# A change to a kernel

A Trainium2 kernel in raw Bass. Each change is traced through the code before it is run; then its result is given, and at the end why.

## The inputs

From the reference program:

~~~python
D_MODEL = 1024
BATCH = 1
SEQ = 128
DEPTH = 1
DEC_BATCH = 1
DEC_SEQ = 512
PAST_LEN = 128
GRID_W = 64
HEAD_DIM = 64
N_Q_HEADS = 8
N_KV_HEADS = 2
GQA_GROUP = N_Q_HEADS // N_KV_HEADS
D_ATTN = N_Q_HEADS * HEAD_DIM
D_KV = N_KV_HEADS * HEAD_DIM
RWKV_HEAD = 64
N_RWKV_HEADS = 8
D_RWKV = N_RWKV_HEADS * RWKV_HEAD
DECAY_LORA = 32
AAA_LORA = 32
GATE_LORA = 96
D_RWKV_IN = 3 * D_RWKV + 2 * DECAY_LORA + 2 * AAA_LORA + GATE_LORA
D_IN = D_ATTN + 2 * D_KV + D_RWKV_IN
D_MIX = D_ATTN + D_RWKV
RWKV_SPLITS = [D_RWKV, 2 * D_RWKV, 3 * D_RWKV, 3 * D_RWKV + 2 * DECAY_LORA, 3 * D_RWKV + 2 * DECAY_LORA + 2 * AAA_LORA]
N_GROUPS = 4
EXPERTS_PER_GROUP = 4
N_EXPERTS = N_GROUPS * EXPERTS_PER_GROUP
TOP_K_FINE = 2
D_EXPERT = 512
Q_BLOCK = 128
ROPE_THETA = 10000.0
NORM_EPS = 1e-6
GN_EPS = 64e-5
DECAY_SCALE = 0.6065306597
kernel_name = 'hymba_gqa_rwkv7_hmoe_diffusion_step'
~~~

The reference program's inputs, by name, type and shape:

~~~text
x_prompt: float32 [1, 128, 1024]
x_sample: float32 [1, 512, 1024]
cache_k: float32 [1, 1, 128, 2, 64]
cache_v: float32 [1, 1, 128, 2, 64]
state_rwkv: float32 [1, 1, 2, 8, 64, 64]
c: float32 [1, 1024]
c_ctx: float32 [1024]
w_mod: float32 [1, 1024, 6144]
b_mod: float32 [1, 6144]
norm1_g: float32 [1, 1024]
norm2_g: float32 [1, 1024]
w_in: float32 [1, 1024, 2528]
mu_shift: float32 [1, 2, 1760]
q_norm_g: float32 [1, 64]
k_norm_g: float32 [1, 64]
w0: float32 [1, 2, 512]
w_lora_up: float32 [1, 2, 32, 512]
a0: float32 [1, 2, 512]
a_lora_up: float32 [1, 2, 32, 512]
g_lora_up: float32 [1, 96, 512]
k_k: float32 [1, 512]
k_a: float32 [1, 512]
r_k: float32 [1, 8, 64]
ln_x_g: float32 [1, 512]
ln_x_b: float32 [1, 512]
w_out: float32 [1, 1024, 1024]
router_c: float32 [1, 1024, 4]
router_c_b: float32 [1, 4]
router_f: float32 [1, 1024, 16]
router_f_b: float32 [1, 16]
exp_gate: float32 [1, 16, 1024, 512]
exp_up: float32 [1, 16, 1024, 512]
exp_down: float32 [1, 16, 512, 1024]
~~~

## The kernel

This version passes the check below. Parts that the changes do not touch are left out, as marked.

~~~python
from contextlib import ExitStack
import numpy as np
import concourse.bass as bass
from concourse import mybir
F32 = mybir.dt.float32
I32 = mybir.dt.int32
ACT = mybir.ActivationFunctionType
ALU = mybir.AluOpType
AX = mybir.AxisListType
P = 128
D = 1024
KT = D // P
T_CTX, T_LAT = 128, 512
T = T_CTX + T_LAT
NTT = T // P
# ... lines 16 to 21 left out
D_RWKV = 512
NC4 = D_RWKV // P
# ... lines 24 to 26 left out
C = 64
NCH = T // C
DS = 0.6065306597
NG, EPG, NE = 4, 4, 16
FE = 512
# ... lines 32 to 37 stand in the diff
SPARE_ROW = NE * T
EPS = 1e-6
GN_EPS = 64e-5
GRID_W = 64
BIG = 3.0e38
_CONST = {}
def _const_cols():
    at = 0
    for name, n in (("ident", P), ("sel", 2 * P), ("istack", C), ("upto", 2 * P), ("blockones", P),
                    ("spare", P), ("eye32", 32), ("eye16", 256),
                    ("rope_c", 4 * HD), ("rope_s", 4 * HD), ("nsel", 40), ("bsel", NTT * P),
                    ("ones", P), ("stricttri", P), ("prio", 4), ("tile_iota", NE), ("expert_row", NE),
                    ("tie", NE), ("rank_of", NE), ("cap_rows", NE), ("out_row", NE), ("gain_rows", 1)):
# ... lines 51 to 61 stand in the diff
    q = np.arange(P)
    half, pos = q // C, q % C
    put("ident", np.eye(P))
    put("istack", pos[:, None] == np.arange(C)[None])
# ... lines 66 to 71 left out
    s, t = pos[:, None], np.arange(C)[None]
    later = np.stack([(t > s), (t < s)], 1).astype(np.float32)
    incl = np.stack([(t >= s), (t <= s)], 1).astype(np.float32)
    cross = (s // 32 != t // 32).astype(np.float32)[:, None]
# ... lines 76 to 81 stand in the diff
    inv = (10000.0 ** (-np.arange(0, hh, 2, dtype=np.float32) / hh)).astype(np.float32)
    tok = np.arange(T_LAT)
    rc = np.zeros((T_LAT, HD), np.float32)
    rs = np.zeros((T_LAT, HD), np.float32)
# ... lines 86 to 108 left out
class Chain:
    def __init__(self, eng, sem):
        self.eng, self.sem, self.n = eng, sem, 0
    def __call__(self, ins):
        self.n += 1
        ins.then_inc(self.sem, 1)
        self.eng.wait_ge(self.sem, self.n)
def build(nc, x_prompt, x_sample, cache_k, cache_v, state_rwkv, c, c_ctx, w_mod, b_mod, norm1_g, norm2_g, w_in,
# ... lines 117 to 120 left out
    with ctx:
        phase_sems = []
        def sem(name):
            one = nc.alloc_semaphore(name)
            phase_sems.append(one)
            return one
        top = [0]
        arena = ctx.enter_context(nc.sbuf_tensor("arena", [P, 53000], F32))
        ps = ctx.enter_context(nc.psum_tensor("ps", [P, 8, 512], F32))
        def view(at, *shape):
            n = int(np.prod(shape))
            assert at + n <= 53000, (at, n)
            v = arena[:, at:at + n]
            if len(shape) == 1:
                return v
            names = "abcdef"[:len(shape)]
            return v.rearrange("p (%s) -> p %s" % (" ".join(names), " ".join(names)), **dict(zip(names, shape)))
# ... lines 138 to 149 left out
        ident, istack, ones, blockones = cst("ident"), cst("istack"), cst("ones"), cst("blockones")
        stricttri = cst("stricttri")
        eye32 = cst("eye32")
        mask_s = view(_CONST["bsel"][0], 2, 2, 2 * C)
# ... lines 154 to 161 left out
        LORA_AT = top[0]
# ... lines 163 to 171 left out
        wsel = take(2, NTT)
        slot_f = take(2, NTT)
        COND_AT = top[0]
        cond32 = take(KT, 35)
        vcache = take(P)
        back_i = ctx.enter_context(nc.sbuf_tensor("back_i", [P, 2 * NTT], I32))
# ... lines 178 to 180 left out
        CB = top[0]
        rws = view(CB, NET, T)
        qk = view(CB + NET * T, NTT, D_ATTN + D_KV)
        vv = view(CB + NET * T + NTT * (D_ATTN + D_KV), NTT, D_KV)
        R = CB + NET * T + NTT * D_QKV
# ... lines 186 to 192 stand in the diff
        xs = view(at, NTT, D); at += NTT * D
        shift1 = view(at, 2, D); gain1 = view(at + 2 * D, 2, D); at += 4 * D
        ring = view(at, 3, KT, 512); at += 3 * KT * 512
        hT = view(at, KT, T); at += KT * T
# ... lines 197 to 204 left out
        z_set, z_done = sem("ztile_set"), nc.alloc_semaphore("zero_done")
        ZERO_BEHIND = {6: range(0, 7), 7: (7,), 8: (8,), 9: (9,), 10: (10,)}
        ZERO_LATE = range(11, NE)
        def zero_region(sp, e, ztile):
            sp.dma_start(xg_d[e * T:(e + 1) * T, :].rearrange("(p b) (h n) -> p (b h) n", p=P, n=512),
                         ztile.unsqueeze(1).to_broadcast([P, 2 * NTT, 512])).then_inc(z_done, 16)
# ... lines 211 to 222 left out
        def chunk_of(what):
            kind, j = what
# ... lines 225 to 251 left out
        at = max(at, MIX_SUMS_END)
# ... lines 253 to 264 left out
        sq = qn
# ... lines 266 to 302 left out
        with nc.Block() as block:
            @block.sync
            def _(sp):
                for n, (what, slot) in enumerate(order1):
                    src, w = chunk_of(what)
                    if held_by[what]:
                        kind, j = held_by[what]
# ... lines 310 to 317 left out
                    sp.dma_start(ring[:, slot, :, 0:w], src).then_inc(ld_ring[slot], 16)
# ... lines 319 to 325 left out
                    if n == 5:
                        sp.dma_start(const[:, EARLY_CONST:], consts[:, EARLY_CONST:NCONST]).then_inc(ld_const2, 16)
# ... lines 328 to 331 left out
                for g in range(2):
                    sp.wait_ge(row_ok, g + 1)
                    for cc in range(2):
                        sp.dma_start(mod_d[cc, 2048 * g:2048 * (g + 1)].rearrange("(j n) -> j n", n=512),
                                     mrow2[4 * cc:4 * cc + 4, g, :]).then_inc(st_row[g], 16)
# ... lines 337 to 339 left out
            def _(pool):
                pool.memset(cond32, 0.0).then_inc(cond_zero, 1)
                pool.memset(raw, 0.0).then_inc(raw_zero, 1)
                pool.memset(ztile, 0.0).then_inc(z_set, 1)
                pool.wait_ge(h_ok, 1)
                for dst, src in small:
                    pool.dma_start(dst, src, allow_slow_non_contiguous=True).then_inc(ld_small, 16)
                for z in range(2):
                    pool.dma_start(lora_w[64 * z:64 * z + 32, :], w_lora_up[0, z]).then_inc(ld_small, 16)
                    pool.dma_start(lora_w[64 * z + 32:64 * z + 33, :], w0[0, z].unsqueeze(0)).then_inc(ld_small, 16)
                    for g in range(2):
                        pool.dma_start(lora_a[64 * g + 32 * z:64 * g + 32 * z + 32, :], a_lora_up[0, z]).then_inc(ld_small, 16)
                for g in range(2):
                    for cc in range(2):
                        pool.dma_start(brow2[4 * cc:4 * cc + 4, g, :], b_mod[0, 2048 * (1 + g):2048 * (2 + g)].rearrange(
                            "(j n) -> j n", n=512)).then_inc(ld_brow[g], 16)
                pool.wait_ge(h_ok, NTT)
                pool.memset(g2row[0:8, :], 1.0).then_inc(g2_ones, 1)
                pool.wait_ge(g2_ones, 1)
                for cc in range(2):
                    pool.dma_start(g2row[4 * cc:4 * cc + 2, :], norm2_g[0].rearrange("(j n) -> j n", n=512)).then_inc(ld_g2, 16)
# ... lines 361 to 457 left out
            def _(dve):
# ... lines 459 to 549 left out
                for n, e in enumerate(E_ORDER):
# ... lines 551 to 553 left out
                    for k, off in ((0, 0), (1, 2)):
                        for (a, b), base in (((0, T_CTX), 0), ((T_CTX, T), T_CTX + 1)):
                            ins = dve.scalar_tensor_tensor(o[:, a:b], r_[:, base + off:base + off + b - a],
# ... lines 557 to 585 left out
            def _(pe):
# ... lines 587 to 599 left out
                def h_turn(tt):
                    pe.wait_ge(h_ok, tt + 1)
                    if tt >= 2:
                        pe.wait_ge(hT_ok, tt - 1)
                    b = 2 * (tt % 2)
                    for k in range(KT):
                        mm = pe.transpose(ps[:, b + k // 4, (k % 4) * P:(k % 4 + 1) * P], htmp[:, tt % 2, k * P:(k + 1) * P], ident)
                    mm.then_inc(hT_mm, 1)
# ... lines 608 to 701 left out
        at = CHM + 8 * NC4 * T
# ... lines 703 to 708 left out
        zrow = view(53000 - 512, 512)
# ... lines 710 to 792 left out
        first_mm, first_out, ld_mask = sem("first_diag_mm"), sem("first_diag_ok"), sem("ld_mask")
        ROUND = ((0, 1, 2), (3, 4))
        PV = 6
        with nc.Block() as block:
            @block.sync
            def _(sp):
                sp.wait_ge(z_again, 1)
# ... lines 800 to 807 stand in the diff
                for u in range(2):
# ... lines 809 to 815 stand in the diff
                def bonus_sums(c4):
                    pe.wait_ge(rk_ok, c4 + 1)
                    if c4:
# ... lines 819 to 945 left out
            def _(act):
# ... lines 947 to 954 left out
                def key_factors(c4):
                    act.wait_ge(siga_ok, 2 * c4 + 2)
                    for z in range(2):
                        act.activation(part(z, K_, c4), part(z, B_, c4), ACT.Identity, bias=ka1v[:, c4:c4 + 1],
                                       scale=kav[:, c4:c4 + 1]).then_inc(kf_ok, 1)
                def exps(n, p):
# ... lines 961 to 964 left out
                    last = C - 1 if z == 0 else 0
# ... lines 966 to 1138 left out
            def _(pool):
                nc.clear_and_free_semaphores(phase_sems)
# ... lines 1141 to 1224 left out
        with nc.Block() as block:
# ... lines 1226 to 1255 left out
            def _(pool):
                for s in range(STEPS):
                    if s >= 2:
                        pool.wait_ge(y_mm, s - 1)
                    u = UV[s % 2]
                    if s:
                        pool.wait_ge(u_zero, 2 * s)
                    for w in range(2):
                        for jh in range(2):
                            c_ = chunk_at(w ^ jh, s)
                            heads = rows(vt, c_ % 2)[:, c_ // 2].rearrange("q p j n -> q (p j) n")
                            pool.tensor_copy(rows(u, 1 - w)[:, w, jh::2], heads[:, jh::2]).then_inc(ld_v[s % 2], 1)
                            pool.wait_ge(ld_v[s % 2], 4 * (s // 2) + 2 * w + jh + 1)
                    for w in range(2):
                        if s or w:
                            pool.wait_ge(u_zero, 2 * s + w)
                        pool.memset(rows(u, w)[:, w], 0.0).then_inc(u_zero, 1)
                    if s == 0:
                        pool.wait_ge(u_zero, 2)
                        pool.memset(states[0], 0.0).then_inc(zeroed, 1)
                        pool.wait_ge(zeroed, 1)
            @block.tensor
            def _(pe):
# ... lines 1279 to 1289 left out
                def inner(s):
# ... lines 1291 to 1294 left out
                    for p in range(2):
                        for j in range(NC4):
                            h = p * NC4 + j
                            for z in range(2):
                                X = (T1 if z == 0 else T2)[g % 2]
# ... lines 1300 to 1583 left out
        XS = 53000 - NTT * D
        xs2 = view(XS, NTT, D)
        gate2 = view(XS - 2 * D, 2, D)
        RING, PIECE = XS - 2 * D - 9 * KT * FE, KT * FE
# ... lines 1588 to 1591 left out
        wg = [view(RING + j * PIECE, KT, FE) for j in (1, 7, 5)]
        wu = [view(RING + j * PIECE, KT, FE) for j in (2, 3, 6)]
        wd = [view(RING + j * PIECE, 4, D) for j in (8, 4, 0)]
        assert CB + HALF + 4 * D <= RING + PIECE and CB + 2 * HALF <= RING + PIECE and RING + 3 * PIECE <= CHM
        assert CHM + 2 * KT * 512 <= RING + 6 * PIECE and CHM + (NCH + 4) * CHUNK + HALF <= RING + 8 * PIECE
        ld_g, ld_u, ld_d = ([sem(f"{n}_{u}") for u in range(3)] for n in ("ld_gate_w", "ld_up_w", "ld_down_w"))
        ld_xg, y_st = [sem("ld_xg_0"), sem("ld_xg_1")], sem("y_stored")
# ... lines 1599 to 1608 left out
        xg = [view(P, D), view(CB + D, D)]
        SEGS = [[] for _ in range(NR)]
        FIRST_ROUND, LAST_ROUND = [], []
# ... lines 1612 to 1628 left out
        def small_view(*shape):
            v = view(lv[0], *shape)
            lv[0] += int(np.prod(shape))
            assert lv[0] <= LORA_AT + 4 * D_RWKV
            return v
        gmean, gvar = small_view(NCH * NC4), small_view(NCH * NC4)
        logits = small_view(NTT, NG + NE)
        mxc, m2c, gsum, m1f, m2f, e2 = (small_view(NTT) for _ in range(6))
# ... lines 1637 to 1645 left out
        sq, sq2 = small_view(NE, NE), small_view(NE, NE)
        plan_f, over_f = small_view(2, NE), small_view(1 + 2 * NOV)
        back_f, limit_f = small_view(2, NTT), small_view(2, NTT)
# ... lines 1649 to 1661 left out
        with nc.Block() as block:
# ... lines 1663 to 1685 left out
            def _(pool):
                for b, (t0, t1) in enumerate(BATCHES):
                    pool.wait_ge(slot_ok, b + 1)
                    for tt in range(t0, t1):
                        for r in range(2):
                            pool.indirect_dma_start(
                                out=xg_d, out_offset=bass.IndirectOffsetOnAxis(ap=slot_i[:, r * NTT + tt:r * NTT + tt + 1], axis=0),
                                in_=h2[tt], in_offset=None).then_inc(scattered[b], 16)
# ... lines 1694 to 1755 left out
            def _(pe):
# ... lines 1757 to 1802 left out
                def route_logits(tt):
                    cc = 0 if tt == 0 else 1
# ... lines 1805 to 1860 left out
            def _(dve):
# ... lines 1862 to 1893 left out
                def routing_weights():
                    dve.wait_ge(ld_cols, 64)
                    for cc in range(2):
                        ins = dve.tensor_tensor(shift_w[:, cc], router, mod_cols[:, 1, cc].unsqueeze(2).to_broadcast([P, KT, NG + NE]), ALU.mult)
                    ins.then_inc(rw_ok, 1)
                    for cc in range(2):
                        ins = dve.tensor_tensor(route_w[:, cc], router, mod_cols[:, 0, cc].unsqueeze(2).to_broadcast([P, KT, NG + NE]), ALU.mult)
                    ins.then_inc(rw_ok, 1)
                def base_row():
                    dve.wait_ge(base_mm, 1)
                    both = ps[:, 1, 160:160 + 2 * KT * (NG + NE)].rearrange("p (c k n) -> p c n k", c=2, k=KT)
                    for cc in range(2):
                        ins = dve.tensor_reduce(base[:, cc], both[:, cc], AX.X, ALU.add)
                    ch(ins)
                    ch(dve.tensor_tensor(base, base, rbias.unsqueeze(1).to_broadcast([P, 2, NG + NE]), ALU.add))
                def residual(tt, halves=(0, 1)):
                    cc = 0 if tt == 0 else 1
# ... lines 1911 to 1914 left out
                    for half in halves:
                        cols = slice(512 * half, 512 * half + 512)
                        dve.wait_ge(mix_mm, 2 * tt + 1 + half)
                        ch(dve.tensor_tensor(h2[tt][:, cols], ps[:, b + half, :], gate1[:, cc, cols], ALU.mult))
                        ins = dve.tensor_tensor(xs2[:, tt, cols], xs2[:, tt, cols], h2[tt][:, cols], ALU.add)
                        if half or tt == NTT - 1:
                            ins.then_inc(x2_ok if half else x2a_ok, 1)
                def scale_of(tt):
# ... lines 1923 to 1927 left out
                    dve.tensor_scalar(ssq[:, tt:tt + 1], ssq[:, tt:tt + 1], 1.0 / D, EPS, ALU.mult, ALU.add).then_inc(v2_ok, 1)
# ... lines 1929 to 1933 left out
                def normed(tt):
                    cc = 0 if tt == 0 else 1
                    ch(dve.scalar_tensor_tensor(h2[tt], xs2[:, tt, :], rstd[:, tt:tt + 1], gain2[:, cc, :], ALU.mult, ALU.mult))
                    dve.tensor_tensor(h2[tt], h2[tt], shift2[:, cc, :], ALU.add).then_inc(h2_ok, 1)
# ... lines 1938 to 1944 left out
                def choose(b, t0, t1):
                    n, ts = t1 - t0, slice(t0, t1)
                    dve.wait_ge(lg_mm, t1)
                    for tt in range(t0, t1):
                        ins = dve.scalar_tensor_tensor(logits[:, tt], ps[:, (0, 0, 1, 1, 0)[tt], tt * 32:tt * 32 + NG + NE], rstd[:, tt:tt + 1],
# ... lines 1950 to 1961 left out
                    dve.tensor_tensor(e2[:, ts], m2f[:, ts], m1f[:, ts], ALU.subtract).then_inc(d2_ok, 1)
                    for r, hot in ((0, hot1), (1, hot2)):
                        ins = dve.tensor_tensor(E12[:, r, ts].rearrange("p t (g e) -> p t g e", g=NG),
# ... lines 1965 to 1967 left out
                def place_rows(b, t0, t1):
                    n, ts = t1 - t0, slice(t0, t1)
                    dve.wait_ge(rank_mm, b + 1)
                    at, bank = rank_at(b), ps[:, 4 + b % 2]
# ... lines 1972 to 2035 left out
        yo, hid, xgT, sg, hidT = view(CB, D), view(CB + 2 * D, FE), view(P + D, KT, P), view(P + 2 * D, FE), view(LORA_AT + 4 * D_RWKV, 4, P)
        assert CB + 2 * D + FE <= RING and P + 2 * D + FE <= _CONST["prio"][0] and lv[0] <= LORA_AT + 4 * D_RWKV
        (xgT_mm, xgT_ok, g6_mm, u6_mm, sg_ok, hsg_ok, hid_ok, hT6_mm, hT6_ok, y6_mm, yo_a, yo_v) = (sem(n) for n in (
# ... lines 2039 to 2049 stand in the diff
            w = 64 if SEGS[r][0][3] == 2 else 32
            return [(QROWS * c, w, n) for n, c0, _, nq in SEGS[r] for c in range(c0, c0 + nq, w // QROWS)]
        def n_over(eng):
            return eng.value_load(over_i[0:1, 0:1], min_val=0, max_val=NOV)
        with nc.Block() as block:
# ... lines 2055 to 2060 stand in the diff
                sp.dma_start(wd[2], down_of(e)).then_inc(ld_d[2], 16)
                order = sorted((3 * FIRST_ROUND[n] + (0, 1, 5)[k], n, k) for n in range(3, NE) for k in range(3))
                for _, n, k in order:
                    r = LAST_ROUND[n - 3]
                    e = expert_at(sp, n)
                    if k == 0:
                        sp.wait_ge(g6_mm, r + 1)
                        sp.dma_start(wg[n % 3], gate_of(e)).then_inc(ld_g[n % 3], 16)
                    elif k == 1:
                        sp.wait_ge(u6_mm, r + 1)
                        sp.dma_start(wu[n % 3], up_of(e)).then_inc(ld_u[n % 3], 16)
# ... lines 2072 to 2084 stand in the diff
                            sp.wait_ge(o_gm, j + 1)
                            sp.dma_start(wg[OSLOT], gate_of(e)).then_inc(o_gate, 16)
                            sp.wait_ge(o_um, j + 1)
# ... lines 2088 to 2093 stand in the diff
                    pe.wait_ge(ld_xg[r % 2], rows_landed(r))
                    for k in range(KT):
                        mm = pe.transpose(ps[:, XT0 + k // 4, (k % 4) * P:(k % 4 + 1) * P], xg[r % 2][:, k::KT], ident)
                    mm.then_inc(xgT_mm, 1)
                def gate_up(r):
                    pe.wait_ge(xgT_ok, r + 1)
                    for w, b, landed_, done in ((wg, GA, ld_g, g6_mm), (wu, UP, ld_u, u6_mm)):
# ... lines 2101 to 2103 left out
                        for k in range(KT):
                            for c, m, n in tiles_of(r):
                                mm = pe.matmul(ps[c:c + m, b, :], xgT[:, k, c:c + m], w[n % 3][:, k, :], start=(k == 0), stop=(k == KT - 1))
                        mm.then_inc(done, 1)
                def h_turn(r):
                    pe.wait_ge(hid_ok, r + 1)
# ... lines 2110 to 2115 stand in the diff
                            pe.wait_ge(ld_d[n % 3], 16 * (n // 3 + 1))
                    pe.wait_ge(hT6_ok, r + 1)
                    if r:
                        pe.wait_ge(yo_a, r)
                        pe.wait_ge(yo_v, r)
                    for half in range(2):
                        for k in range(4):
                            for c, m, n in tiles_of(r):
                                mm = pe.matmul(ps[c:c + m, Y0 + half, :], hidT[:, k, c:c + m], wd[n % 3][:, k, half * 512:(half + 1) * 512],
                                               start=(k == 0), stop=(k == 3))
                    mm.then_inc(y6_mm, 1)
                x_turn(0)
                gate_up(0)
                x_turn(1)
                h_turn(0)
                for r in range(1, NR):
# ... lines 2132 to 2149 stand in the diff
                            mm.then_inc(o_xt, 1)
                            pe.wait_ge(o_xo, j + 1)
                            pe.wait_ge(o_gate, j * 16 + 16)
                            for k in range(KT):
                                mm = pe.matmul(ps[:, GA, :], xgT[:, k, :], wg[OSLOT][:, k, :], start=(k == 0), stop=(k == KT - 1))
                            mm.then_inc(o_gm, 1)
                            pe.wait_ge(o_up, j * 16 + 16)
                            for k in range(KT):
                                mm = pe.matmul(ps[:, UP, :], xgT[:, k, :], wu[OSLOT][:, k, :], start=(k == 0), stop=(k == KT - 1))
                            mm.then_inc(o_um, 1)
                            pe.wait_ge(o_hid, j + 1)
                            for k in range(4):
                                mm = pe.transpose(ps[:, HT, k * P:(k + 1) * P], hid[:, k::4], ident)
                            mm.then_inc(o_ht, 1)
                            pe.wait_ge(o_ho, j + 1)
                            pe.wait_ge(o_down, j * 16 + 16)
                            for half in range(2):
                                for k in range(4):
# ... lines 2168 to 2173 stand in the diff
                    act.wait_ge(g6_mm, r + 1)
                    act.activation(sg, ps[:, GA, :], ACT.Sigmoid).then_inc(sg_ok, 1)
# ... lines 2176 to 2184 stand in the diff
                        act.wait_ge(y_st, 16 * r)
                    act.activation(yo[:, 0:512], ps[:, Y0, :], ACT.Copy).then_inc(yo_a, 1)
                    act.wait_ge(yo_a, r + 1)
                    act.wait_ge(yo_v, r + 1)
                    act.dma_start(yg_d[r * P:(r + 1) * P, :], yo).then_inc(y_st, 16)
# ... lines 2190 to 2194 left out
                h_out(0)
                for r in range(1, NR):
                    sigmoid(r)
                    if r + 1 < NR:
# ... lines 2199 to 2211 stand in the diff
                            act.dma_start(xg[0], xg_d[bass.ds(row, P), :]).then_inc(o_rows, 16)
                            act.wait_ge(o_xt, j + 1)
                            act.activation(xgT, ps[:, XT0:XT0 + 2, :].rearrange("p b (k t) -> p (b k) t", t=P), ACT.Copy).then_inc(o_xo, 1)
                            act.wait_ge(o_gm, j + 2)
                            act.activation(sg, ps[:, GA, :], ACT.Sigmoid).then_inc(o_sg, 1)
                            act.wait_ge(o_ht, j + 1)
# ... lines 2218 to 2227 stand in the diff
                ch = Chain(dve, dve6)
                def wide(v, n):
                    return v.unsqueeze(1).to_broadcast([P, n, v.shape[1]])
                def tall(v, n):
# ... lines 2232 to 2236 left out
                def overflow_table():
                    iota = cst("tile_iota")
# ... lines 2239 to 2253 left out
                def overflow_rows(hot):
                    iota = cst("tile_iota")
# ... lines 2256 to 2268 left out
                def result_rows():
# ... lines 2270 to 2275 left out
                    ch(dve.tensor_tensor(limit_f, slot_f, limit_f, ALU.is_ge))
                    lookup(back_f, ovsum)
                    ch(dve.tensor_tensor(limit_f, limit_f, back_f, ALU.mult))
# ... lines 2279 to 2285 stand in the diff
                    ch(dve.tensor_scalar(m1f[:, ts], e2[:, ts], 1.0, None, ALU.add))
# ... lines 2287 to 2292 stand in the diff
                    dve.wait_ge(hsg_ok, r + 1)
                    dve.wait_ge(u6_mm, r + 1)
                    dve.tensor_tensor(hid, sg, ps[:, UP, :], ALU.mult).then_inc(hid_ok, 1)
                def y_out(r):
                    dve.wait_ge(y6_mm, r + 1)
                    if r:
                        dve.wait_ge(y_st, 16 * r)
                    dve.tensor_copy(yo[:, 512:], ps[:, Y0 + 1, :]).then_inc(yo_v, 1)
                hidden(0)
                hot = overflow_table()
                for r in range(1, NR):
                    hidden(r)
                    if r == 1:
                        overflow_rows(hot)
# ... lines 2307 to 2314 stand in the diff
                    with dve.Fori(0, NOV) as j:
                        with dve.If(j < more):
                            dve.wait_ge(o_sg, j + 1)
                            dve.tensor_tensor(sg, sg, ps[:, GA, :], ALU.mult).then_inc(o_hs, 1)
                            dve.wait_ge(o_hs, j + 1)
                            dve.wait_ge(o_um, j + 2)
# ... lines 2321 to 2359 stand in the diff
        'exp_gate', 'exp_up', 'exp_down']
_OUTS = [((1, T_CTX, D), 'float32'), ((1, T_LAT, D), 'float32'), ((1, 1, T_CTX, NKV, HD), 'float32'),
         ((1, 1, T_CTX, NKV, HD), 'float32'), ((1, 1, 2, 8, HD, HD), 'float32')]
# ... lines 2363 to 2379 left out
~~~

## The check

Each version is built for the chip and then run in the instruction-level simulator with its race detector on. The run must end, and the outputs must be finite and agree with the reference within bounds. A version can fail by a data race, a semaphore race, a deadlock, NaN or inf, wrong values, a read of memory that it has not written, or a refusal by the build. The simulator fills memory that was never written with NaN and refuses most reads of bytes that still belong to an earlier tile.

## Change 1, to the kernel above

~~~diff
--- before.py
+++ after.py
@@ -32,6 +32,7 @@
 QROWS = 32
 CAPQ = (4, 3, 5, 2, 2, 4, 2, 2, 4, 3, 3, 3, 3, 4, 2, 2)
 FIXED = (1, 0)
+STORED = sum(CAPQ) // 4 - 2
 RANK_OF = (14, 15, 0, 8, 9, 1, 10, 11, 2, 4, 5, 6, 7, 3, 12, 13)
 NR = sum(CAPQ) // 4
 NOV = 12
@@ -51,11 +52,12 @@
         _CONST[name] = (at, n)
         at += n
     _CONST["mask_s"] = (at, 8 * C)
+    _CONST["row_iota"] = (at + 8 * C, P)
     return at
 NCONST = _const_cols()
 EARLY_CONST = 3 * P
 def const_table():
-    out = np.zeros((P, NCONST + 8 * C), np.float32)
+    out = np.zeros((P, NCONST + 8 * C + P), np.float32)
     def put(name, value):
         a, n = _CONST[name]
         out[:, a:a + n] = np.asarray(value, np.float32).reshape(P, n)
@@ -76,6 +78,7 @@
     near = ((s // 32 == t // 32) & (s // 16 != t // 16)).astype(np.float32)[:, None]
     own = (half[:, None, None] == (np.arange(2)[:, None] ^ np.arange(2)[None])[None])[:, :, :, None, None]
     put("mask_s", np.where(own, np.stack([later * (cross - near), incl], 2)[:, :, None], np.stack([later, incl], 2)[:, :, None]))
+    put("row_iota", np.broadcast_to(q, (P, P)))
     put("eye32", (q % 32)[:, None] == np.arange(32)[None])
     put("eye16", np.broadcast_to(np.eye(16).reshape(1, 256), (P, 256)))
     hh = HD // 2
@@ -186,7 +189,7 @@
         attn_d = nc.dram_tensor("attn_scratch", (P, NC4 * T), F32, kind="Internal").ap()
         bonus_d = nc.dram_tensor("bonus_scratch", (P, NC4 * T), F32, kind="Internal").ap()
         xg_d = nc.dram_tensor("gathered_tokens", (SPARE_ROW + P, D), F32, kind="Internal").ap()
-        yg_d = nc.dram_tensor("expert_outputs", ((NR + NOV) * P, D), F32, kind="Internal").ap()
+        yg_d = nc.dram_tensor("expert_outputs", (NR * P, D), F32, kind="Internal").ap()
         mod_d = nc.dram_tensor("mod_scratch", (2, 4 * D), F32, kind="Internal").ap()
         MIX_SUMS_END = R + 4 * T + T + PAST + 8 * NC4 * T + 2 * NTT * D_RWKV + 24 * P + T + 120
         at = R
@@ -800,8 +803,8 @@
                 for e in ZERO_LATE:
                     zero_region(sp, e, zrow)
                 sp.dma_start(xg_d[SPARE_ROW:, :].rearrange("p (h n) -> p h n", n=512), zrow.unsqueeze(1).to_broadcast([P, 2, 512])).then_inc(z_done, 16)
-                sp.dma_start(yg_d[NR * P:, :].rearrange("(p b) (h n) -> p (b h) n", p=P, n=512),
-                             zrow.unsqueeze(1).to_broadcast([P, 2 * NOV, 512])).then_inc(z_done, 16)
+                sp.dma_start(yg_d[STORED * P:, :].rearrange("(p b) (h n) -> p (b h) n", p=P, n=512),
+                             zrow.unsqueeze(1).to_broadcast([P, 4, 512])).then_inc(z_done, 16)
                 sp.wait_ge(z_done, 16 * (NE + 2))
             @block.gpsimd
             def _(pool):
@@ -809,7 +812,7 @@
                     pool.wait_ge(st_row[u], 32)
                 pool.memset(zrow, 0.0).then_inc(z_again, 1)
                 pool.wait_ge(kkb_mm, NC4)
-                pool.dma_start(mask_s.rearrange("p z a n -> p (z a n)"), consts[:, NCONST:]).then_inc(ld_mask, 16)
+                pool.dma_start(mask_s.rearrange("p z a n -> p (z a n)"), consts[:, NCONST:NCONST + 8 * C]).then_inc(ld_mask, 16)
                 pool.wait_ge(ld_mask, 16)
             @block.tensor
             def _(pe):
@@ -2039,11 +2042,46 @@
             "xgT_mm", "xgT_ok", "gate_mm", "up_mm", "sig6_ok", "gsig_ok", "hid_ok", "hidT_mm", "hidT_ok", "down_mm",
             "yo_act", "yo_dve"))
         over_ok, dve6 = sem("over_ok"), sem("dve6")
-        (o_rows, o_gate, o_up, o_down, o_xt, o_xo, o_gm, o_um, o_sg, o_hs, o_hid, o_ht, o_ho, o_ym, o_ya, o_yv, o_st) = (sem(n) for n in (
+        (o_rows, o_gate, o_up, o_down, o_xt, o_xo, o_gm, o_um, o_sg, o_hs, o_hid, o_ht, o_ho, o_ym, o_ya, o_yv) = (sem(n) for n in (
             "o_rows", "o_gate_w", "o_up_w", "o_down_w", "o_turned", "o_turn_ok", "o_gate_mm", "o_up_mm", "o_sig", "o_gsig", "o_hid",
-            "o_hid_mm", "o_hidT", "o_down_mm", "o_y_act", "o_y_dve", "o_stored"))
+            "o_hid_mm", "o_hidT", "o_down_mm", "o_y_act", "o_y_dve"))
         GA, UP, XT0, HT, Y0 = 0, 1, 2, 4, 5
-        OSLOT = NE % 3
+        OSLOT = 2
+        assert LAST_ROUND[NE - 3] == STORED and NE % 3 == 1 and not STORED % 2
+        iota = view(LORA_AT - P, P)
+        early_ok, ld_iota, m7_ok, dg_ok, oh_mm, oh_ok, late_mm, yl_ok, yc_ok, f_mm, y7, st7 = (sem(n) for n in (
+            "early_rows_ok", "ld_iota", "weights_by_row", "diagonals_ok", "weights_turned", "weights_by_slot", "late_down_mm",
+            "late_gated", "late_plain", "final_mm", "y7", "st7"))
+        got = [sem(f"gathered_{tt}") for tt in range(NTT)]
+        o_m, o_mt, o_oh, o_fm, o_acc, o_dv, o_end = (sem(n) for n in (
+            "o_by_row", "o_turned_w", "o_by_slot", "o_final_mm", "o_added", "o_dve", "o_end"))
+        row_parts = [wg[1].rearrange("p k n -> p (k n)")[:, D * i:D * (i + 1)] for i in range(4)]
+        row_parts += [wu[1].rearrange("p k n -> p (k n)")[:, D * i:D * (i + 1)] for i in range(4)]
+        yA, yB = row_parts[0:NTT], row_parts[NTT:] + [xg[1], yo]
+        flat0 = wg[0].rearrange("p k n -> p (k n)")
+        y_gated, y_plain = ([flat0[:, D * (2 * i + a):D * (2 * i + a + 1)] for i in range(2)] for a in range(2))
+        hidT_last = wu[0].rearrange("p k n -> p (k n)")[:, 0:512].rearrange("p (k t) -> p k t", t=P)
+        by_row = [sq.rearrange("p a b -> p (a b)")[:, 0:P], sq.rearrange("p a b -> p (a b)")[:, P:],
+                  sq2.rearrange("p a b -> p (a b)")[:, 0:P], sq2.rearrange("p a b -> p (a b)")[:, P:]]
+        one_choice = view(CB + 2 * D + FE, P)
+        slot_a, slot_b = view(LORA_AT + 5 * D_RWKV, 2, P), xg[0].rearrange("p (c t) -> p c t", t=P)
+        assert CB + 2 * D + FE + P <= RING and KT * (NG + NE) + NG + NE + 2 * NTT + 2 * NC4 * NCH >= 2 * P
+        diag_at = view(COND_AT, 3, P)
+        last_diag = small_view(P)
+        rel = small_view(3, 2, NTT)
+        PLAIN = (0, NTT - 1)
+        DIAG = {(0, 0): diag_at[:, 0], (0, 1): diag_at[:, 1], (NTT - 1, 0): diag_at[:, 2], (NTT - 1, 1): last_diag}
+        ORDER7 = (1, 2, 3, 0, 4)
+        BANKS7 = {1: slice(0, 2), 2: slice(4, 8, 3), 3: slice(5, 7), 0: slice(2, 4), 4: slice(0, 2)}
+        YB = (Y0, XT0)
+        BATCH_IN, BATCHES7 = {3: 0, 9: 1, 10: 2}, ((8, 9), (0, 1, 2, 3), (4, 5, 6, 7))
+        def by_slot(i, tt):
+            n = i * NTT + tt
+            return slot_b[:, n] if n < 8 else slot_a[:, n - 8]
+        o_by_slot, o_by_row = flat0[:, 0:NTT * P].rearrange("p (t s) -> p t s", s=P), flat0[:, D:D + NTT * P].rearrange("p (t s) -> p t s", s=P)
+        o_scaled = flat0[:, 2 * D:3 * D]
+        def halves7(v):
+            return v.rearrange("p (h n) -> p h n", h=2)
         def tiles_of(r):
             if len(SEGS[r]) == 1:
                 return [(0, P, SEGS[r][0][0])]
@@ -2055,6 +2093,7 @@
             @block.sync
             def _(sp):
                 e = expert_at(sp, 2)
+                sp.dma_start(iota, consts[:, NCONST + 8 * C:]).then_inc(ld_iota, 16)
                 sp.dma_start(wg[2], gate_of(e)).then_inc(ld_g[2], 16)
                 sp.dma_start(wu[2], up_of(e)).then_inc(ld_u[2], 16)
                 sp.dma_start(wd[1], exp_down[0, FIXED[1]].rearrange("(p k) n -> p k n", p=P)).then_inc(ld_d[1], 16)
@@ -2072,13 +2111,17 @@
                     else:
                         sp.wait_ge(y6_mm, r + 1)
                         sp.dma_start(wd[n % 3], down_of(e)).then_inc(ld_d[n % 3], 16)
+                def store(tt):
+                    dst = y_prompt[0] if tt == 0 else y_sample[0, (tt - 1) * P:tt * P, :]
+                    sp.dma_start(dst, yA[tt]).then_inc(st7, 16)
+                for n, tt in enumerate(ORDER7):
+                    sp.wait_ge(y7, n + 1)
+                    store(tt)
                 sp.wait_ge(over_ok, 1)
                 more = n_over(sp)
                 with sp.If(more > 0):
-                    held = LAST_ROUND[NE - 3]
-                    sp.wait_ge(g6_mm, held + 1)
-                    sp.wait_ge(u6_mm, held + 1)
-                    sp.wait_ge(y6_mm, held + 1)
+                    sp.wait_ge(late_mm, 4)
+                    sp.wait_ge(st7, 16 * NTT)
                     with sp.Fori(0, NOV) as j:
                         with sp.If(j < more):
                             e = sp.value_load(over_i[0:1, bass.ds(j + 1, 1)], min_val=0, max_val=NE - 1)
@@ -2088,6 +2131,20 @@
                             sp.dma_start(wu[OSLOT], up_of(e)).then_inc(o_up, 16)
                             sp.wait_ge(o_ym, j + 1)
                             sp.dma_start(wd[OSLOT], down_of(e)).then_inc(o_down, 16)
+                    sp.wait_ge(o_end, 1)
+                    for tt in range(NTT):
+                        store(tt)
+                    sp.wait_ge(st7, 32 * NTT)
+                sp.wait_ge(st7, 16 * NTT)
+            @block.gpsimd
+            def _(pool):
+                pool.wait_ge(early_ok, 1)
+                pool.wait_ge(y_st, 16 * STORED)
+                for tt in ORDER7:
+                    for r, dst in enumerate((yA, yB)):
+                        pool.indirect_dma_start(
+                            out=dst[tt], out_offset=None, in_=yg_d,
+                            in_offset=bass.IndirectOffsetOnAxis(ap=back_i[:, r * NTT + tt:r * NTT + tt + 1], axis=0)).then_inc(got[tt], 16)
             @block.tensor
             def _(pe):
                 def x_turn(r):
@@ -2110,6 +2167,31 @@
                     for k in range(4):
                         mm = pe.transpose(ps[:, HT, k * P:(k + 1) * P], hid[:, k::4], ident)
                     mm.then_inc(hT6_mm, 1)
+                def oh_turn(b):
+                    pe.wait_ge(m7_ok, b + 1)
+                    if b:
+                        pe.wait_ge(oh_ok, b)
+                    for a, n in enumerate(BATCHES7[b]):
+                        mm = pe.transpose(ps[:, 7, a * P:(a + 1) * P], by_row[a], ident)
+                    mm.then_inc(oh_mm, 1)
+                def late_half(r, half):
+                    turned_, bank = (hidT, Y0) if r == STORED else (hidT_last, XT0)
+                    for k in range(4):
+                        for c, m, n in tiles_of(r):
+                            mm = pe.matmul(ps[c:c + m, bank + half, :], turned_[:, k, c:c + m], wd[n % 3][:, k, half * 512:(half + 1) * 512],
+                                           start=(k == 0), stop=(k == 3))
+                    mm.then_inc(late_mm, 1)
+                def late_rows(tt, i, first, last):
+                    src = (y_plain if tt in PLAIN else y_gated)[i]
+                    for half in range(2):
+                        mm = pe.matmul(ps[:, BANKS7[tt], :][:, half], by_slot(i, tt), src[:, 512 * half:512 * half + 512], start=first, stop=last)
+                    if last:
+                        mm.then_inc(f_mm, 1)
+                def early_rows(tt):
+                    pe.wait_ge(got[tt], 32)
+                    for r, rows_ in enumerate((yA, yB)):
+                        for half in range(2):
+                            pe.matmul(ps[:, BANKS7[tt], :][:, half], DIAG[tt, r], rows_[tt][:, 512 * half:512 * half + 512], start=(r == 0), stop=False)
                 def down(r):
                     for n, _, q0, _ in SEGS[r]:
                         if q0 == 0:
@@ -2132,18 +2214,49 @@
                     gate_up(r)
                     if r + 1 < NR:
                         x_turn(r + 1)
-                    down(r - 1)
-                    h_turn(r)
-                down(NR - 1)
+                    if r <= STORED:
+                        down(r - 1)
+                        h_turn(r)
+                    if r in BATCH_IN:
+                        oh_turn(BATCH_IN[r])
+                pe.wait_ge(ld_d[(NE - 3) % 3], 16 * ((NE - 3) // 3 + 1))
+                pe.wait_ge(hT6_ok, STORED + 1)
+                pe.wait_ge(yo_a, STORED)
+                pe.wait_ge(yo_v, STORED)
+                late_half(STORED, 0)
+                h_turn(NR - 1)
+                late_half(STORED, 1)
+                for n in (NE - 2, NE - 1):
+                    pe.wait_ge(ld_d[n % 3], 16 * (n // 3 + 1))
+                pe.wait_ge(hT6_ok, NR)
+                late_half(NR - 1, 0)
+                late_half(NR - 1, 1)
+                pe.wait_ge(oh_ok, 3)
+                pe.wait_ge(dg_ok, 1)
+                pe.wait_ge(yl_ok, 2)
+                late_rows(1, 0, True, False)
+                late_rows(2, 0, True, False)
+                pe.wait_ge(yc_ok, 2)
+                late_rows(3, 0, True, False)
+                pe.wait_ge(yl_ok, 4)
+                for tt in (1, 2, 3):
+                    late_rows(tt, 1, False, True)
+                pe.wait_ge(yc_ok, 4)
+                for tt in PLAIN:
+                    if tt:
+                        pe.wait_ge(y7, 1)
+                    early_rows(tt)
+                    late_rows(tt, 0, False, False)
+                    late_rows(tt, 1, False, True)
                 pe.wait_ge(over_ok, 1)
                 more = n_over(pe)
                 with pe.If(more > 0):
-                    for one in (o_gm, o_um, o_ym):
+                    for one in (o_gm, o_um, o_ym, o_acc):
                         pe.nop().then_inc(one, 1)
-                    pe.wait_ge(yo_a, NR)
-                    pe.wait_ge(yo_v, NR)
+                    pe.wait_ge(y7, NTT)
                     with pe.Fori(0, NOV) as j:
                         with pe.If(j < more):
+                            pe.wait_ge(o_acc, j * NTT + 1)
                             pe.wait_ge(o_rows, j * 16 + 16)
                             for k in range(KT):
                                 mm = pe.transpose(ps[:, XT0 + k // 4, (k % 4) * P:(k % 4 + 1) * P], xg[0][:, k::KT], ident)
@@ -2168,6 +2281,20 @@
                                     mm = pe.matmul(ps[:, Y0 + half, :], hidT[:, k, :], wd[OSLOT][:, k, half * 512:(half + 1) * 512],
                                                    start=(k == 0), stop=(k == 3))
                             mm.then_inc(o_ym, 1)
+                            pe.wait_ge(o_m, j + 1)
+                            for tt in range(NTT):
+                                mm = pe.transpose(ps[:, XT0 + tt // 4, (tt % 4) * P:(tt % 4 + 1) * P], o_by_row[:, tt], ident)
+                            mm.then_inc(o_mt, 1)
+                            pe.wait_ge(o_oh, j + 1)
+                            pe.wait_ge(o_ya, j + 1)
+                            pe.wait_ge(o_yv, j + 1)
+                            for tt in range(NTT):
+                                if tt >= 2:
+                                    pe.wait_ge(o_acc, j * NTT + tt)
+                                for half in range(2):
+                                    mm = pe.matmul(ps[:, (GA, Y0)[tt % 2] + half, :], o_by_slot[:, tt], yo[:, 512 * half:512 * half + 512],
+                                                   start=True, stop=True)
+                                mm.then_inc(o_fm, 1)
             @block.scalar
             def _(act):
                 def sigmoid(r):
@@ -2176,9 +2303,17 @@
                 def x_out(r):
                     act.wait_ge(xgT_mm, r + 1)
                     act.activation(xgT, ps[:, XT0:XT0 + 2, :].rearrange("p b (k t) -> p (b k) t", t=P), ACT.Copy).then_inc(xgT_ok, 1)
+                def oh_out(b):
+                    act.wait_ge(oh_mm, b + 1)
+                    dst = (slot_a, slot_b[:, 0:4], slot_b[:, 4:8])[b]
+                    act.activation(dst, ps[:, 7, 0:P * len(BATCHES7[b])].rearrange("p (c t) -> p c t", t=P), ACT.Copy).then_inc(oh_ok, 1)
+                def y_late(i):
+                    for half in range(2):
+                        act.wait_ge(late_mm, 2 * i + half + 1)
+                        act.activation(y_plain[i][:, 512 * half:512 * half + 512], ps[:, YB[i] + half, :], ACT.Copy).then_inc(yc_ok, 1)
                 def h_out(r):
                     act.wait_ge(hT6_mm, r + 1)
-                    act.activation(hidT, ps[:, HT, :].rearrange("p (k t) -> p k t", t=P), ACT.Copy).then_inc(hT6_ok, 1)
+                    act.activation(hidT if r < NR - 1 else hidT_last, ps[:, HT, :].rearrange("p (k t) -> p k t", t=P), ACT.Copy).then_inc(hT6_ok, 1)
                 def y_out(r):
                     act.wait_ge(y6_mm, r + 1)
                     if r:
@@ -2199,13 +2334,17 @@
                         x_out(r + 1)
                     if r + 3 < NR:
                         load_rows(act, r + 3)
-                    y_out(r - 1)
+                    if r <= STORED:
+                        y_out(r - 1)
                     h_out(r)
-                y_out(NR - 1)
-                act.wait_ge(y_st, 16 * NR)
+                    if r in BATCH_IN:
+                        oh_out(BATCH_IN[r])
+                y_late(0)
+                y_late(1)
                 act.wait_ge(over_ok, 1)
                 more = n_over(act)
                 with act.If(more > 0):
+                    act.wait_ge(y7, NTT)
                     with act.Fori(0, NOV) as j:
                         with act.If(j < more):
                             row = act.value_load(over_i[0:1, bass.ds(j + 1 + NOV, 1)], min_val=0, max_val=SPARE_ROW)
@@ -2218,10 +2357,9 @@
                             act.activation(hidT, ps[:, HT, :].rearrange("p (k t) -> p k t", t=P), ACT.Copy).then_inc(o_ho, 1)
                             act.wait_ge(o_ym, j + 2)
                             act.activation(yo[:, 0:512], ps[:, Y0, :], ACT.Copy).then_inc(o_ya, 1)
-                            act.wait_ge(o_ya, j + 1)
-                            act.wait_ge(o_yv, j + 1)
-                            act.dma_start(yg_d[bass.ds(j * P + NR * P, P), :], yo).then_inc(o_st, 16)
-                            act.wait_ge(o_st, j * 16 + 16)
+                            act.wait_ge(o_mt, j + 1)
+                            act.activation(o_by_slot, ps[:, XT0:XT0 + 2, :].rearrange("p b (c t) -> p (b c) t", t=P)[:, 0:NTT], ACT.Copy).then_inc(o_oh, 1)
+                            act.wait_ge(o_acc, j * NTT + NTT + 1)
                             act.activation(sg[:, 0:1], sg[:, 0:1], ACT.Copy)
             @block.vector
             def _(dve):
@@ -2279,7 +2417,10 @@
                     lookup(back_f, outE)
                     ch(dve.tensor_tensor(back_f, back_f, limit_f, ALU.add))
                     ch(dve.tensor_tensor(back_f, back_f, slot_f, ALU.add))
-                    ch(dve.tensor_copy(back_i[:, :], back_f.rearrange("p r t -> p (r t)")))
+                    ch(dve.tensor_scalar(limit_f, back_f, float(NR * P - 1), None, ALU.min))
+                    dve.tensor_copy(back_i[:, :], limit_f.rearrange("p r t -> p (r t)")).then_inc(early_ok, 1)
+                    for i in range(3):
+                        ch(dve.tensor_scalar(rel[:, i], back_f, -float((STORED + i) * P), None, ALU.add))
                 def weigh(t0, t1):
                     ts = slice(t0, t1)
                     ch(dve.tensor_reduce(gsum[:, ts], expc[:, ts], AX.X, ALU.add))
@@ -2287,6 +2428,39 @@
                     ch(dve.tensor_tensor(m1f[:, ts], m1f[:, ts], gsum[:, ts], ALU.mult))
                     ch(dve.reciprocal(wsel[:, 0, ts], m1f[:, ts]))
                     ch(dve.tensor_tensor(wsel[:, 1, ts], wsel[:, 0, ts], e2[:, ts], ALU.mult))
+                def weight_of(step, to, i, tt):
+                    step(dve.scalar_tensor_tensor(to, iota, rel[:, i, 0, tt:tt + 1], wsel[:, 0, tt:tt + 1].to_broadcast([P, P]), ALU.is_equal, ALU.mult))
+                    step(dve.scalar_tensor_tensor(one_choice, iota, rel[:, i, 1, tt:tt + 1], wsel[:, 1, tt:tt + 1].to_broadcast([P, P]), ALU.is_equal, ALU.mult))
+                    return dve.tensor_tensor(to, to, one_choice, ALU.add)
+                def weights_by_row(b):
+                    dve.wait_ge(ld_iota, 16)
+                    if b:
+                        dve.wait_ge(oh_mm, b)
+                    for a, n in enumerate(BATCHES7[b]):
+                        ch(weight_of(ch, by_row[a], n // NTT, n % NTT))
+                    dve.tensor_copy(one_choice[:, 0:1], by_row[0][:, 0:1]).then_inc(m7_ok, 1)
+                def diagonals():
+                    for (tt, r), to in DIAG.items():
+                        ch(dve.tensor_scalar(to, ident, wsel[:, r, tt:tt + 1], None, ALU.mult))
+                    dve.tensor_copy(one_choice[:, 0:1], ident[:, 0:1]).then_inc(dg_ok, 1)
+                def gated(i):
+                    for half in range(2):
+                        cols = slice(512 * half, 512 * half + 512)
+                        dve.wait_ge(late_mm, 2 * i + half + 1)
+                        dve.tensor_tensor(y_gated[i][:, cols], gate2[:, 1, cols], ps[:, YB[i] + half, :], ALU.mult).then_inc(yl_ok, 1)
+                def early_sum(tt):
+                    dve.wait_ge(got[tt], 32)
+                    ch(dve.scalar_tensor_tensor(yA[tt], yB[tt], e2[:, tt:tt + 1], yA[tt], ALU.mult, ALU.add))
+                    ch(dve.scalar_tensor_tensor(yA[tt], yA[tt], wsel[:, 0, tt:tt + 1], gate2[:, 1], ALU.mult, ALU.mult))
+                    ch(dve.tensor_tensor(yA[tt], yA[tt], xs2[:, tt, :], ALU.add))
+                def final(n, tt):
+                    dve.wait_ge(f_mm, n + 1)
+                    both_ = ps[:, BANKS7[tt], :]
+                    if tt in PLAIN:
+                        ch(dve.tensor_tensor(halves7(yA[tt]), halves7(gate2[:, 0 if tt == 0 else 1]), both_, ALU.mult))
+                        dve.tensor_tensor(yA[tt], yA[tt], xs2[:, tt, :], ALU.add).then_inc(y7, 1)
+                    else:
+                        dve.tensor_tensor(halves7(yA[tt]), halves7(yA[tt]), both_, ALU.add).then_inc(y7, 1)
                 def hidden(r):
                     dve.wait_ge(sg_ok, r + 1)
                     dve.tensor_tensor(sg, sg, ps[:, GA, :], ALU.mult).then_inc(hsg_ok, 1)
@@ -2307,8 +2481,19 @@
                     if r == 2:
                         result_rows()
                         weigh(0, NTT)
-                    y_out(r - 1)
-                y_out(NR - 1)
+                    if r == 4:
+                        diagonals()
+                    if r in BATCH_IN:
+                        weights_by_row(BATCH_IN[r])
+                    if r <= STORED:
+                        y_out(r - 1)
+                early_sum(1)
+                early_sum(2)
+                gated(0)
+                early_sum(3)
+                gated(1)
+                for n, tt in enumerate(ORDER7):
+                    final(n, tt)
                 dve.wait_ge(over_ok, 1)
                 more = n_over(dve)
                 with dve.If(more > 0):
@@ -2321,39 +2506,22 @@
                             dve.tensor_tensor(hid, sg, ps[:, UP, :], ALU.mult).then_inc(o_hid, 1)
                             dve.wait_ge(o_ym, j + 2)
                             dve.tensor_copy(yo[:, 512:], ps[:, Y0 + 1, :]).then_inc(o_yv, 1)
-        yA, yB = view(CB, NTT, D), view(CB + NTT * D, NTT, D)
-        got, y7, st7, dve7 = [sem(f"gathered_{tt}") for tt in range(NTT)], sem("y7"), sem("st7"), sem("dve7")
-        first7 = sem("first7")
-        with nc.Block() as block:
-            @block.gpsimd
-            def _(pool):
-                for tt in range(NTT):
-                    for r, dst in enumerate((yA, yB)):
-                        pool.indirect_dma_start(
-                            out=dst[:, tt, :], out_offset=None, in_=yg_d,
-                            in_offset=bass.IndirectOffsetOnAxis(ap=back_i[:, r * NTT + tt:r * NTT + tt + 1], axis=0)).then_inc(got[tt], 16)
-            @block.vector
-            def _(dve):
-                ch = Chain(dve, dve7)
-                for tt in range(NTT):
-                    cc = 0 if tt == 0 else 1
-                    dve.wait_ge(got[tt], 32)
-                    dve.wait_ge(first7, tt + 1)
-                    ch(dve.scalar_tensor_tensor(yA[:, tt, :], yB[:, tt, :], wsel[:, 1, tt:tt + 1], yA[:, tt, :], ALU.mult, ALU.add))
-                    ch(dve.tensor_tensor(yA[:, tt, :], yA[:, tt, :], gate2[:, cc, :], ALU.mult))
-                    dve.tensor_tensor(yA[:, tt, :], yA[:, tt, :], xs2[:, tt, :], ALU.add).then_inc(y7, 1)
-            @block.scalar
-            def _(act):
-                for tt in range(NTT):
-                    act.wait_ge(got[tt], 32)
-                    act.activation(yA[:, tt, :], yA[:, tt, :], ACT.Copy, scale=wsel[:, 0, tt:tt + 1]).then_inc(first7, 1)
-            @block.sync
-            def _(sp):
-                for tt in range(NTT):
-                    sp.wait_ge(y7, tt + 1)
-                    dst = y_prompt[0] if tt == 0 else y_sample[0, (tt - 1) * P:tt * P, :]
-                    sp.dma_start(dst, yA[:, tt, :]).then_inc(st7, 16)
-                sp.wait_ge(st7, 16 * NTT)
+                            done = [0]
+                            def step(ins):
+                                done[0] += 1
+                                ins.then_inc(o_dv, 1)
+                                dve.wait_ge(o_dv, j * (4 * NTT + 1) + done[0])
+                            for tt in range(NTT):
+                                step(weight_of(step, o_by_row[:, tt], 2, tt))
+                            step(dve.tensor_scalar(rel[:, 2], rel[:, 2], -float(P), None, ALU.add))
+                            dve.tensor_copy(one_choice[:, 0:1], o_by_row[:, 0, 0:1]).then_inc(o_m, 1)
+                            for tt in range(NTT):
+                                cc = 0 if tt == 0 else 1
+                                dve.wait_ge(o_acc, j * NTT + tt + 1)
+                                dve.wait_ge(o_fm, j * NTT + tt + 1)
+                                step(dve.tensor_tensor(halves7(o_scaled), halves7(gate2[:, cc]), ps[:, (GA, Y0)[tt % 2]:(GA, Y0)[tt % 2] + 2, :], ALU.mult))
+                                dve.tensor_tensor(yA[tt], yA[tt], o_scaled, ALU.add).then_inc(o_acc, 1)
+                    dve.tensor_copy(one_choice[:, 0:1], ident[:, 0:1]).then_inc(o_end, 1)
 _INS = ['x_prompt', 'x_sample', 'cache_k', 'cache_v', 'state_rwkv', 'c', 'c_ctx', 'w_mod', 'b_mod', 'norm1_g',
         'norm2_g', 'w_in', 'mu_shift', 'q_norm_g', 'k_norm_g', 'w0', 'w_lora_up', 'a0', 'a_lora_up', 'g_lora_up',
         'k_k', 'k_a', 'r_k', 'ln_x_g', 'ln_x_b', 'w_out', 'router_c', 'router_c_b', 'router_f', 'router_f_b',
~~~

### Trace

1. Hunks in order.
- `STORED = sum(CAPQ)//4 - 2`; constant table gains `row_iota` of 128 columns after `mask_s`.
- `yg_d` shrinks to NR·P rows; the zero fill covers rows from STORED·P; the mask load gets an end column.
- `o_st` goes; OSLOT becomes 2; new semaphores, and views over `wg[0]`, `wg[1]`, `wu[0]`, `wu[1]`, `xg`, `yo`, `sq`, `sq2`, `cond32`/`vcache`, LORA space.
- SP: iota load, stores by `y7`, overflow tail. Pool: gathers inside this block.
- PE: `oh_turn`, `late_half`, `late_rows`, `early_rows`, overflow sums. ACT: `oh_out`, `y_late`, `hidT_last`. DVE: clamped `back_i`, `rel`, weights, diagonals, `gated`, `early_sum`, `final`.
- The last block, with `first7` and `dve7`, goes.

2. Constants. The CAPQ sum is 48, so NR = 12 and STORED = 10. Running sums are 4,7,12,14,16,20,22,24,28,31,34,37,40,44,46,48. Expert place 13 holds quarters 40–43, so LAST_ROUND[13] = 10; places 14 and 15 share round 11. The assert holds: 16 % 3 = 1 and 10 is even. The zero source `[P, 4, 512]` matches 256 rows as b=2, h=2. `z_done` still receives NE+2 increments.

3. Can the gather overwrite live weights? Pool waits `early_ok` and `y_st` 160. ACT stores rounds 0–9 only, so the count is exactly 160. The store of round 9 needs `down(9)`, which PE issues after `gate_up(10)` and `x_turn(11)`. The Trainium skill (TensorE) states that MATMULs complete in program order. So `wg[1]`, `wu[1]` (place 13, the last user of slot 1) and `xg[1]` are done. `yo` is the source of the completed store, and nothing but the gather writes it again before the overflow tail.

4. Gathered values. `limit_f = min(back_f, 1535)` fills `back_i`; its copy raises `early_ok`. Rows 1280–1535 of `yg_d` are zero and no longer written, so late and overflow choices gather zero. `rel` uses unclamped `back_f`, less 1280, 1408 and 1536. Both gathers increment `got[tt]`, and readers wait for the full 32.

5. Does PE lose a producer of `y6_mm`? `down` now runs for rounds 0–9, so it ends at 10. SP needs `y6_mm` 9 for place 13 (place 10 ends in round 8), and 10 for places 14 and 15. No wait exceeds 10. The down-weight waits are 80, 80 and 96 for places 13, 14 and 15, matching five, five and six loads.

6. Batches. At r=3 PE passes `h_turn(3)` and waits `m7_ok` 1; DVE produces it after `hidden(3)`. ACT reaches `oh_out(0)` after `y_out(2)`, whose `yo_v` DVE supplies after the weights. At r=9 and r=10, DVE waits `oh_mm` 1 and 2, both from earlier rounds. Bank 7 is guarded by `oh_ok`. No cycle appears. `slot_b` overwrites `xg[0]` at r=9, but `x_turn(10)` precedes `oh_turn(1)` on PE.

7. Weight layout. `by_row[token, slot]` is transposed to `[slot, token]`, the lhsT that `late_rows` needs. Batch (8,9) goes to `slot_a`; 0–7 go to `slot_b`; `by_slot` agrees. `iota` row values are 0–127. The two-tensor DVE inputs all start at partition 0.

8. Late rounds. `late_half(10,·)` uses `hidT`, while `h_out(11)` goes to `hidT_last` in `wu[0]`, dead after `gate_up(11)`. Banks 5 and 6 wait `yo_a` and `yo_v` 10. Banks 2 and 3 were emptied by `x_out(11)`, which `gate_up(11)` awaited. `y_plain` and `y_gated` overwrite `wg[0]` after `late_mm`, hence after `gate_up(11)`.

9. Are `y_late` and `gated` ordered? ACT waits `late_mm` 1 and reads bank 5; DVE waits the same value and reads bank 5, and no semaphore separates the two. The same happens for banks 6, 2 and 3. The Trainium skill (PSUM) counts two engines reading one bank and quadrant at once as a collision, so on silicon this is a hazard. On bytes it is read against read; neither result depends on order. DVE also first passes `early_sum(1)` and `early_sum(2)`, which await gathers, so overlap is possible rather than certain. This stays open: it depends on whether the check counts unordered reads.

10. Final sums. Banks 0 and 1 (tt=1) are free after `hid_ok` 12; banks 4 and 7 after `hT6_ok` 12 and `oh_ok` 3; banks 5 and 6 after `yl_ok` 2 and `yc_ok` 2; banks 2 and 3 after `yl_ok` 4 and `yc_ok` 4. Token tile 4 reuses 0 and 1 after `y7` 1, the final of tile 1. Each bank has one `start=True` matmul first. `f_mm` follows 1,2,3,0,4, matching ORDER7. Gated tiles carry gate2 in both halves of the sum; plain tiles multiply once in `final`. The ratio `e2` times `wsel[0]` gives `wsel[1]`.

11. Overflow tail. PE's nop takes `o_acc` to 1 and DVE first waits for 1, so the two incrementers are ordered. `o_dv` steps per trip: 15 + 1 + 5 = 21 = 4·NTT+1. PE reuses GA at tt=2 after `o_acc` ≥ 2 (j=0), the completed tile 0. `o_end` follows the last accumulation, and SP waits it before storing again; `st7` then reaches 160. `wd[2]` waits `late_mm` 4.

12. Space. `diag_at` needs 384 of the 280+128 at COND_AT. `slot_a` is covered by 270 ≥ 256 in the new assert, though the views there are left out, as are the start of `lv` and the owner of `LORA_AT - P`. No contradiction is printed.

13. Weighing. Values, counts and reuse close. The riskiest new access is the shared reading of banks 5, 6, 2 and 3 in step 9; writes there are closed by `yc_ok` and `yl_ok`, while read against read is open. The gather over slot 1 closes at `pool.wait_ge(y_st, 16 * STORED)`. The forecast is a pass, with a bank conflict as the main alternative.

Verdict before the run: it passes the check (chance of passing: 60 in 100).

### Result

The version failed with a data race.

~~~text
PsumBankConflict: PSUM bank conflict (core 0): DVE READ(ps) and the earlier Activation READ(ps) both use PSUM bank 5, partitions 0-31, and nothing orders them: the earlier instruction is Activation instruction #471 and engine DVE is only synchronized with Activation instructions through #469.
Prior Instruction I-8997 : ACT Activation wait:S[late_down_mm]>=1 out=[dt.float32@arena_set+14088:[[53000, 128], [1, 512]]] in=[dt.float32@ps_set+2560:[[4096, 128], [1, 512]], 0, 1, 0] func=ActivationFunctionType.Copy  update:S[late_plain]++1
Current Instruction I-9354 : DVE TensorTensor wait:S[late_down_mm]>=1 out=[dt.float32@arena_set+13064:[[53000, 128], [1, 512]]] in=[dt.float32@arena_set+46856:[[53000, 128], [1, 512]], dt.float32@ps_set+2560:[[4096, 128], [1, 512]]] op=AluOpType.mult  update:S[late_gated]++1
~~~

## Trying a fix

Step 9 found it: Activation #471 (I-8997) is `y_late(0)`, half 0, and I-9354 is `gated(0)`, half 0. Both read bank 5 after `late_down_mm` 1. Each later half repeats this; DVE must wait for that half's `yc_ok`.

~~~diff
--- before.py
+++ after.py
@@ -2448,4 +2448,5 @@
                         cols = slice(512 * half, 512 * half + 512)
                         dve.wait_ge(late_mm, 2 * i + half + 1)
+                        dve.wait_ge(yc_ok, 2 * i + half + 1)
                         dve.tensor_tensor(y_gated[i][:, cols], gate2[:, 1, cols], ps[:, YB[i] + half, :], ALU.mult).then_inc(yl_ok, 1)
                 def early_sum(tt):
~~~

`yc_ok` reaches 1 to 4 as the copies of banks 5, 6, 2 and 3 complete, so each DVE read follows its Activation read. `y_late` waits only for `late_mm`, so no cycle forms, and PE's existing waits still guard bank reuse. No count or space changes. The main risk is a second fault behind this one, in the final sums, the views over left-out lines or the overflow tail. Chance of passing: 83 in 100.

The patched version passed the check.

The run confirms that `gated` waiting for `yc_ok` leaves no conflict that the check reports; the patched version was not run on a chip. The patch cures the fault: each `yc_ok` count marks a finished ACT copy of that half. It fixes the order of the two reads of one half, the ACT copy first; DVE reading a half first would also have been safe had ACT waited for it. Reads of different halves may still overlap, since they use different banks. The `late_mm` wait kept above it is now redundant, since ACT waits for the same count first.

## Why change 1 failed

The rule that decides the case is in the message and in the Trainium skill's PSUM page: two engines may not access one bank and quadrant at once, reads included. A shared wait on the matmul releases both engines and orders neither after the other.

Before the change these banks were kept apart. In the printed lines of that block, ACT read `Y0` and DVE read `Y0 + 1` in `y_out` and in the overflow trips, and only ACT read the `XT0` banks.

A chip can be harmed: the skill page reports `PSUM_COLLISION`, status 1004 and mostly wrong read data when such reads overlap. Whether these two would overlap on a chip was not run.

The trace in hindsight. Step 9 found the pair, both waits and the banks, then went wrong in weighing them: "it is read against read; neither result depends on order". The same step had rightly called the pair a hazard on silicon, and this sentence set that aside. The skill page it cited says that colliding reads mostly return wrong data, ScalarE read with VectorE read included.

It also left open "whether the check counts unordered reads", although the check runs with a race detector on and the page it cited makes no exception for reads. "Overlap is possible rather than certain" was the wrong test: what counts is that nothing orders the pair, and the gathers awaited before `gated` do not order DVE after this ACT copy.

Step 13 repeated the error: it rightly called the writes closed, but it left the reads open and still forecast a pass. The kernel before the change also showed the needed separation for one shared bank: in `hidden`, DVE waits `sg_ok` before reading `GA`, which ACT has read.

The other printed counts, such as 12 rounds, `STORED` = 10 and `y_st` 160, recount correctly, and the patched version passed with them unchanged.

To carry over. When a change lets ScalarE and VectorE both access one PSUM bank and quadrant, whether at the same bytes or not, look for waits that order one access after the other, because a shared wait on the matmul releases both. Two reads of one PSUM bank and quadrant by different engines count as a conflict when nothing orders them.
